# A change to a kernel

A Trainium2 kernel in raw Bass. Each change is traced through the code before it is run; then its result is given, and at the end why.

## The inputs

From the reference program:

~~~python
D_MODEL = 1024
BATCH = 1
SEQ = 512
DEPTH = 1
D_MIX = D_MODEL
D_A = D_MIX // 2
D_B = D_MIX - D_A
N_HEADS_A = 8
HEAD_DIM_A = D_A // N_HEADS_A
N_GROUPS_B = 8
GROUP_DIM_B = D_B // N_GROUPS_B
CHUNK = 128
CONV_WIDTH = 31
D_IN = 2 * D_A + 2 * D_B
D_FF = -(-8 * D_MODEL // (3 * 256)) * 256
N_MOD = 6
EPS = 1e-6
DEPTH_2 = 2
HEAD_DIM = 64
FOX_HEADS = 8
NSA_HEADS = 8
NSA_KV_GROUPS = 2
NSA_GROUP_SIZE = NSA_HEADS // NSA_KV_GROUPS
CMP_BLOCK = 32
CMP_STRIDE = 16
SLC_BLOCK = 64
N_SELECT = 16
WINDOW = 512
Q_BLOCK = 128
POOL_WINDOWS = (2, 4, 8, 16)
POOL_GROUP = D_MODEL // len(POOL_WINDOWS)
FFN_HIDDEN = -(-8 * D_MODEL // (3 * 256)) * 256
RMS_EPS = 1e-6
NEG_INF = -1e30
BIG = 1e30
N_EVEN = (DEPTH_2 + 1) // 2
N_ODD = DEPTH_2 // 2
MIX_WIDTH = (FOX_HEADS + NSA_HEADS) * HEAD_DIM
KV_DIM = NSA_KV_GROUPS * HEAD_DIM
IN_COLS = sum(IN_SIZES)
_drawn_inputs = setup_inputs
def setup_inputs(seed=0):
    out = dict(first_inputs(seed))
    for name, value in second_inputs(seed + 1).items():
        if name != "x":
            out[name + "_2"] = value
    return out
def setup_inputs(seed=0):
    import zlib
    import numpy as np
    out = dict(_drawn_inputs(seed))
    spreads = {}
    factors = {'b_in': 4.644, 'a_ln_g': 4.483, 'a_ln_b': 8.0, 'b_conv_b': 4.27, 'b_gn_b': 6.684}
    for name, (base, spread) in spreads.items():
        noise = np.random.default_rng([zlib.crc32(name.encode()), seed]).standard_normal(out[name].shape)
        drawn = base * np.exp(spread * noise) if base else spread * noise
        out[name] = __import__('jax').numpy.asarray(drawn.astype(out[name].dtype))
    for name, factor in factors.items():
        out[name] = (out[name] * factor).astype(out[name].dtype)
    return out
~~~

## The kernel

This version passes the check below. Parts that the changes do not touch are left out, as marked.

~~~python
from contextlib import ExitStack
import numpy as np
import concourse.bass as bass
from concourse import mybir
F32 = mybir.dt.float32
F32R = mybir.dt.float32r
ALU = mybir.AluOpType
ACT = mybir.ActivationFunctionType
P = 128
S = 512
D = 1024
C = D // P
TC = S // P
DA = D // 2
CA = DA // P
HA = 8
GB = 8
TAPS = 31
FF = 2816
CF = FF // P
KH = CF // 2
NH = 8
DH = 64
# ... lines 24 to 33 stand in the diff
for _n, _w in _SIZES:
    COL[_n] = _at
    _at += _w
NVEC = _at
ADA_N = 8
ADA_A = 2 * C
ADA_B = (ADA_N - 4) * C
# ... lines 41 to 45 left out
ROUND, N0, O0 = {}, {}, {}
# ... lines 47 to 49 left out
    ROUND[_n], N0[_n], O0[_n] = _r, _b, _o
# ... lines 51 to 53 left out
def build_program(nc, xT, vec, ada_w, w_in, w_out, ffi, ffo, ln_rows, ws, bs, att_w, att_out, bf, pe, w1, w2,
                  pool_w, f2i, f2o, outT):
    ctx = ExitStack()
    with ctx:
        def sb(name, shape, dt=F32):
            return ctx.enter_context(nc.sbuf_tensor(name, shape, dt))
# ... lines 60 to 65 left out
        HH = sb("h_hi", [P, C, S], F32R)
        with ExitStack() as sub:
            HS = sub.enter_context(nc.sbuf_tensor("h_scratch", [P, C, S], F32))
        HL = sb("h_lo", [P, C, S], F32R)
        TMP = sb("tmp", [P, 2, S])
        TMP2 = sb("tmp2", [P, 2, S])
        VEC = sb("vec_sb", [P, NVEC])
        MOD = sb("mod", [P, 64])
# ... lines 74 to 78 left out
        STAT = sb("stat", [P, 16])
        NHALF = sb("nhalf", [P, 4])
        ACC = TMP2[:, 0, :]
        DG = TMP2[:, 1, :]
        LX, LA, LE, NG = TMP[0:NH, 0, :], TMP[0:NH, 1, :], TMP2[0:NH, 0, :], TMP2[0:3 * NH, 1, :]
        PS = [ctx.enter_context(nc.psum_tensor(f"bank{i}", [P, S], F32)) for i in range(2)]
        QB = ctx.enter_context(nc.psum_tensor("bank23", [P, 2, S], F32))
        TB = ctx.enter_context(nc.psum_tensor("bank45", [P, 2, S], F32))
# ... lines 87 to 93 stand in the diff
            U = lb("u_act", [P, CA, S])
            V = lb("v_act", [P, CA, S])
            Y = lb("y_pad", [P, CA, S + TAPS])
            SIG = lb("sig", [P, S])
            CV = lb("conv", [P, CA, S])
            VT = lb("v_tok", [P, TC, DA])
            LNR = lb("ln_rows_sb", [P, 2, DA])
            WS = lb("ws_sb", [P, HA, P])
            BS = lb("bs_sb", [P, CA, P])
            YA = V
# ... lines 104 to 106 left out
            BN = lb("bn", [P, TC, 6])
            MV = lb("mv", [P, TC, 2])
            R32 = lb("r32", [P, 3, 32])
            AAC = lb("ada_acc", [P, 2, D])
            YP = lb("y_shifted", [P, 2, 4, S + 4 * (QUADS - 1)])
            WC = lb("conv_w_tiles", [P, 2, 4 * QUADS, 32])
            D32 = lb("eye32", [P, 32])
            AWB = lb("ada_w", [P, 4, D])
            R8 = SIG[0:GB, :]
        with ExitStack() as life:
# ... lines 117 to 120 left out
            AH = lb2("ao_hi", [P, C, S], F32R)
            AL = lb2("ao_lo", [P, C, S], F32R)
# ... lines 123 to 125 left out
            PT = lb2("p_t", [P, 2, 2 * S])
            FQ = [lb2(f"fq{i}", [P, S]) for i in range(2)]
            FK = [lb2(f"fk{i}", [P, S]) for i in range(2)]
            NQ = [lb2(f"nq{i}", [P, S]) for i in range(2)]
            KS = lb2("k_slc", [P, S])
            KW = lb2("k_win", [P, S])
            VF = lb2("vf", [P, S])
            VST = lb2("v_slc_tok", [P, TC, P])
            VWT = lb2("v_win_tok", [P, TC, P])
            FVT = lb2("fv_tok", [P, TC, P])
# ... lines 136 to 140 left out
            MSK = lb2("mask", [P, S])
# ... lines 142 to 151 left out
            ALB = lb2("alibi", [P, 2, S])
# ... lines 153 to 174 left out
        ev = [sem(f"bank{i}_evacuated") for i in range(2)]
        raw_used = sem("raw_block_used")
        ld_ada = [sem(f"ada_block_loaded{i}") for i in range(4)]
        ada_used = sem("ada_block_added")
# ... lines 179 to 181 left out
        ada_sum = sem("ada_vector_summed")
        ld_x, ld_vec, ld_ln, ld_ws, ld_bs, ld_att = (sem(n) for n in (
            "x_loaded", "vec_loaded", "ln_loaded", "ws_loaded", "bs_loaded", "att_const_loaded"))
        const_ready, pool_chain, c_ready, mod_ready = (sem(n) for n in (
# ... lines 186 to 194 left out
        n_sq = sem("norm_squares")
# ... lines 196 to 215 left out
        nj, at = {}, [0] * 6
        for q, (k, *counts) in enumerate(kinds):
            nj[k] = Norm(q + 1, at, counts[2])
            at = [a + b for a, b in zip(at, counts)]
        def split_hi(n, par, s, kc, rnd, first=False):
            nc.scalar.wait_ge(ld[s], 16 * (rnd + 1))
            if not first:
                nc.scalar.wait_ge(mm, n - 1)
            nc.scalar.activation(WH[par][:, 0:kc * P], RAW[s][:, 0:kc * P], ACT.Copy).then_inc(whi, 1)
        def split_lo(n, par, s, kc):
            nc.vector.wait_ge(whi, n + 1)
            nc.vector.tensor_tensor(WL[par][:, 0:kc * P], RAW[s][:, 0:kc * P],
                                    WH[par][:, 0:kc * P].bitcast(F32), ALU.subtract).then_inc(wlo, 1)
# ... lines 229 to 259 left out
        def block(n, par, kc, hi, lo, k0, bank, start, stop, ready=None, between=None):
            pe_ = nc.tensor
            pe_.wait_ge(wlo, n + 1)
            for k in range(kc):
                if ready is not None:
                    pe_.wait_ge(n_lo, ready + k + 1)
                w_h, w_l = WH[par][:, k * P:(k + 1) * P], WL[par][:, k * P:(k + 1) * P]
                pe_.matmul(bank[:, :], w_h, hi[:, k0 + k, :], start=start and k == 0, stop=False)
                pe_.matmul(bank[:, :], w_h, lo[:, k0 + k, :], start=False, stop=False)
                last = pe_.matmul(bank[:, :], w_l, hi[:, k0 + k, :], start=False, stop=stop and k == kc - 1)
                if between is not None and k < kc - 1:
                    between(k)
            last.then_inc(mm, 1)
# ... lines 273 to 318 left out
        def pe_sum(nj_):
            nc.tensor.wait_ge(n_acc, nj_.acc_end)
            for i in range(TC):
                m = nc.tensor.matmul(NS[:, i:i + 1], ACC[:, i * P:(i + 1) * P], ONE[:, 0:1], start=True, stop=True)
            m.then_inc(n_used, 1)
        def pe_bcast(nj_, bank=None):
            nc.tensor.wait_ge(n_dg, nj_.count)
            nc.tensor.matmul((RB if bank is None else bank)[:, :], ONE[:, :], DG, start=True, stop=True).then_inc(n_rb, 1)
# ... lines 327 to 337 left out
        def dve_mean(nj_, width):
            nc.vector.wait_ge(n_used, nj_.used + 1)
            nc.vector.tensor_scalar(STAT[:, 0:4], NS[:, 0:4], 1.0 / width, EPS, ALU.mult, ALU.add).then_inc(n_ms, 1)
        def dve_diag(nj_, width, mean=True):
            if mean:
                dve_mean(nj_, width)
            diag(nj_, 4)
# ... lines 345 to 368 left out
        def sq_p1(k):
            return (U if k < CA else V)[:, k % CA, :]
        def sq_m(k):
            return M[:, k, :]
        def act_squares(nj_, K, src, ready, dst):
            for k in range(K):
                ready(k)
                nc.scalar.activation(dst(k), src(k), ACT.Square).then_inc(n_sq, 1)
# ... lines 377 to 383 left out
        def act_parts(nj_, K, k0=0, shift=None):
            for k in range(K):
# ... lines 386 to 388 left out
                else:
                    nc.scalar.activation(HH[:, k0 + k, :], TMP[:, k % 2, :], ACT.Identity,
                                         bias=shift(k)).then_inc(n_hi, 1)
# ... lines 392 to 411 left out
        def vcol(name, k):
            return VEC[:, COL[name] + k:COL[name] + k + 1]
# ... lines 414 to 455 left out
        def dve_add_normed(nj_, xs):
            nc.vector.wait_ge(n_rb, nj_.count)
            def add(k):
# ... lines 459 to 516 left out
        def dve_ffi_scaled(name, s, g, t, rq):
# ... lines 518 to 522 left out
            else:
                nc.vector.wait_ge(s["silu"], j + 1)
                nc.vector.wait_ge(wlo, N0[name] + 4 * g + t + 2)
                nc.vector.tensor_tensor(TMP2[:, t // 2, :], TMP[:, t // 2, :], PS[1][:, :],
                                        ALU.mult).then_inc(ev[1], 1)
                nc.vector.wait_ge(ev[1], O0[name] // 2 + j + 1)
                nc.vector.tensor_tensor(TMP2[:, t // 2, :], TMP2[:, t // 2, :], RQ, ALU.mult).then_inc(s["hid"], 1)
                nc.vector.wait_ge(s["hid_hi"], j + 1)
                nc.vector.tensor_tensor(FL[:, bass.ds(j, 1), :], TMP2[:, t // 2:t // 2 + 1, :],
                                        FH[:, bass.ds(j, 1), :].bitcast(F32), ALU.subtract).then_inc(s["hid_lo"], 1)
        def dve_ffi(name, s, g, t):
            j, o = 2 * g + t // 2, O0[name] // 2 + 2 * g + t // 2
            if t % 2 == 1:
                nc.vector.wait_ge(mm, N0[name] + 4 * g + t + 1)
                nc.vector.wait_ge(ev[0], o + 1)
                nc.vector.wait_ge(wlo, N0[name] + 4 * g + t + 2)
                nc.vector.tensor_tensor(TMP2[:, t // 2, :], TMP[:, t // 2, :], PS[1][:, :],
                                        ALU.mult).then_inc(ev[1], 1)
                nc.vector.wait_ge(s["hid_hi"], j + 1)
# ... lines 542 to 548 stand in the diff
            "vcf", "vct", "vctc", "vt", "vtc")}
        a6 = {k: sem("a6_" + k) for k in (
            "sel", "stg", "fvt", "fvc", "qk", "sc", "cs", "ex", "cm", "rc", "nm", "tr", "pt", "pv", "oh", "ol")}
        p10 = {k: sem("p10_" + k) for k in ("u", "z", "cs", "d", "e", "h", "in", "inv")}
# ... lines 553 to 561 left out
        def _(sp):
            sp.dma_start(VEC[:, :], vec).then_inc(ld_vec, 16)
            def load(s, src, width):
                sp.dma_start(RAW[s][:, 0:width], src).then_inc(ld[s], 16)
# ... lines 566 to 569 left out
            sp.dma_start(X[:, :, :], xT).then_inc(ld_x, 16)
            with sp.Fori(1, 4) as r:
                for s in range(4):
                    sp.wait_ge(raw_used, 4 * (r - 1) + s + 1)
                    load(s, ada_block(4 * r + s), D)
            def load_ada(i, src):
                sp.dma_start(AWB[:, i % 4, :], src).then_inc(ld_ada[i % 4], 16)
            for s in range(4):
                sp.wait_ge(raw_used, ADA_A - 3 + s)
                load(s, w_in[s], D)
# ... lines 580 to 599 stand in the diff
                    for h in range(HA):
                        half = h % 2
                        sp.dma_start(BS[64 * half:64 * half + 64, h // 2, :], bs[h:h + 1, :].to_broadcast([64, P])).then_inc(ld_bs, 16)
# ... lines 603 to 613 stand in the diff
                        sp.wait_ge(wlo, N0[name] + 4 * g + s - 3)
                        load(s, src[bass.ds(base + 4 * g + s, 1), :, :].rearrange("a p n -> (a p) n"), width)
            stream("ffi0", ffi, C * P)
            stream("ffo0", ffo, KH * P)
# ... lines 618 to 622 left out
            for s in range(4):
                sp.wait_ge(wlo, N0["ffi2"] - 3 + s)
                load(s, pool_w[s], 4 * P)
            for s in range(4):
                sp.wait_ge(raw_used, ADA_A + s + 1)
# ... lines 628 to 630 left out
            for k in range(C):
                sp.wait_ge(xs[4], k + 1)
# ... lines 633 to 635 left out
        def _(pool):
# ... lines 637 to 656 left out
            chain(pool.memset(Y[:, :, S + TAPS - 1:S + TAPS], 0.0))
            chain(pool.tensor_tensor(D32[:, :], IDN[:, 0:32], IDN[:, 32:64], ALU.add))
            for t in (2, 3):
                chain(pool.tensor_tensor(D32[:, :], D32[:, :], IDN[:, 32 * t:32 * t + 32], ALU.add))
            pool.memset(ONE[:, :], 1.0).then_inc(const_ready, 1)
            for b in range(2):
                pool.sem_inc(ev[b], 1)
            pool_sum(nj["n1"], C, sq_p1)
# ... lines 665 to 678 stand in the diff
                               pattern=[[0, HA], [1, P]], channel_multiplier=-1).then_inc(const_ready, 1)
            pool.wait_ge(j1["msv"], 1)
            pool.tensor_tensor(STAT[:, 12:16], STAT[:, 8:12], NHALF[:, :], ALU.pow).then_inc(j1["rsv"], 1)
            for q, sq in (("nb", lambda k: Y[:, k, 0:S]), ("na", sq_p1)):
                pool_sum(nj[q], CA, sq)
                pool_rsqrt(nj[q])
            pool_rsqrt(nj["n2"])
            pool.wait_ge(ada_sum, 6)
# ... lines 687 to 736 left out
            for r, q in (("r1", "q1"), ("r2", "q2")):
# ... lines 738 to 746 left out
                if q == "q2":
                    for k in range(C):
# ... lines 749 to 752 left out
                        pool.tensor_tensor(PTM[:, k % 2, :], PCS[:, k % 2, 16:], PCS[:, k % 2, 16 - w:16 - w + S],
                                           ALU.subtract).then_inc(p10["e"], 1)
# ... lines 755 to 758 left out
        def _(pe_):
            def ada_sums(j, bank, sem_, count):
                pe_.wait_ge(sem_, count)
                for k in range(C):
                    acc = (AAC[:, j % 2, :] if j < ADA_N - 2 else LACC[:, j - ADA_N + 2, :])[:, k * P:(k + 1) * P]
                    m = pe_.matmul(bank[:, C * j + k:C * j + k + 1], acc, ONE[:, 0:1],
                                   start=True, stop=True)
                m.then_inc(ada_sum, 1)
            pe_.wait_ge(const_ready, 1)
            pe_sum(nj["n1"])
# ... lines 769 to 781 stand in the diff
                            pe_.wait_ge(wlo, n + 1)
                        pe_.wait_ge(n_lo, ready + step + 1)
                        m = part(0, order[step], step)
                        if step == C - 1:
                            m.then_inc(mm, 1)
                    if step >= LAG:
                        if step == LAG:
                            pe_.wait_ge(ev[1], bank_count)
                            pe_.wait_ge(wlo, n + 2)
# ... lines 791 to 818 stand in the diff
                pe_.wait_ge(j1["rc"], 1)
                for i in range(TC):
                    m = pe_.transpose(NS[0:GB, i * P:(i + 1) * P], R32[:, 2, 8 * i:8 * i + 8], IDN[:, :])
                m.then_inc(j1["r8t"], 1)
            def group_scale(c):
# ... lines 824 to 835 stand in the diff
                        m = pe_.transpose((PS[2], PS[3], PS[4], PS[7])[i][:, c * P:(c + 1) * P],
                                          V[:, c, i * P:(i + 1) * P], IDN[:, :])
                    m.then_inc(j1["vt"], 1)
            def spatial(c):
                if c == 0:
                    pe_.wait_ge(const_ready, 2)
                    pe_.wait_ge(j1["ln"], TC)
                if c >= 2:
                    pe_.wait_ge(j1["ya1"], c - 1)
                for i in range(TC):
                    for h in range(2):
                        m = pe_.matmul(PS[2 + c % 2][64 * h:64 * h + 64, i * P:(i + 1) * P],
# ... lines 848 to 886 stand in the diff
            pe_phase("ffi0", HH, HL, nj["n2"].lo)
            for j in range(2):
                ada_sums(ADA_N - 2 + j, PS[5], late_used, C * (j + 1))
            pe_down("ffo0", ff[0]["hid_lo"])
            pe_sum(nj["nf"])
            pe_bcast(nj["nf"])
            pe_sum(nj["q0"])
            pe_bcast(nj["q0"])
            def lin(name, g, t, ready=None, between=None):
                pe_.wait_ge(ev[t % 2], O0[name] // 2 + 2 * g + t // 2)
# ... lines 897 to 900 left out
            pe_.wait_ge(ev[1], O0["att5"] // 2 + 1)
# ... lines 902 to 923 left out
            def lin_step(name, j, k, first=None, last=None):
                t, n = j % 2, N0[name] + j
                hi, lo = (AH, AL) if name == "att_out" else (HH, HL)
# ... lines 927 to 960 left out
            def qk(it, x):
# ... lines 962 to 977 left out
                else:
                    L = (i + 1) * P
# ... lines 980 to 989 left out
            def turn(it, x):
                kind, i = PAIRS[x]
                X_ = NP_ * it + x
# ... lines 993 to 1008 left out
            def pv(it, x):
                kind, i = PAIRS[x]
                X_ = NP_ * it + x
# ... lines 1012 to 1024 left out
                else:
                    vt = {"fox": FVT, "slc": VST, "win": VWT}[kind]
# ... lines 1027 to 1091 left out
            pe_sum(nj["r4"])
            pe_bcast(nj["r4"])
        @blk.scalar
        def _(act):
            act.wait_ge(ld_vec, 16)
            act.activation(CACT[:, :], VEC[:, COL["c"]:COL["c"] + C], ACT.Silu).then_inc(c_ready, 1)
            act.wait_ge(ld_x, 16)
            act_squares(nj["n1"], C, lambda k: X[:, k, :], lambda k: None, sq_p1)
# ... lines 1100 to 1134 stand in the diff
                if n < 8:
                    if n % 2 == 0:
                        act.activation(V[:, c, :], PS[0][:, :], ACT.Identity, bias=vcol("b_in", n)).then_inc(ev[0], 1)
                    else:
                        if c >= 1:
                            act.wait_ge(j1["y"], c)
                        act.activation(SIG[:, :], PS[1][:, :], ACT.Sigmoid, bias=vcol("b_in", n)).then_inc(ev[1], 1)
                elif n < 12:
                    if n == 8:
                        act.wait_ge(j1["y"], CA)
# ... lines 1145 to 1154 stand in the diff
                         lambda g, t: act_gated(nj["n2"], "w_out", 4 * g + t, t % 2, 2 * g + t // 2))
            act_parts(nj["n2"], C, shift=lambda k: MOD[:, 24 + k:25 + k])
            phase_splits("ffi0", act, act_step, lambda g, t: act_ffi("ffi0", ff[0], g, t))
            phase_splits("ffo0", act, act_step,
                         lambda g, t: act_gated(nj["nf"], "ffo0", 2 * g + t // 2, t // 2, g) if t % 2 else None)
            act_squares(nj["q0"], C, lambda k: X[:, k, :], lambda k: act.wait_ge(xs[0], k + 1), sq_m)
            act_parts(nj["q0"], C)
            def evac5(g, t):
                act.wait_ge(mm, N0["att5"] + 4 * g + t + 1)
                bank, b = PS[t % 2], t % 2
                if (g, t) == (0, 0):
                    act.wait_ge(ld_small, 16 * 3)
                    act.activation(LX, bank[0:NH, :], ACT.Identity, bias=BF[:, 0:1]).then_inc(ev[b], 1)
# ... lines 1168 to 1170 left out
                    act.activation(LA, LE, ACT.Ln, bias=1.0).then_inc(a5["lnx"], 1)
# ... lines 1172 to 1204 left out
            def att_block(j):
# ... lines 1206 to 1208 left out
                dst = (FQ[j // 4 % 2], FK[j // 4 % 2], VF, NQ[j // 4 % 2])[t]
                act.activation(dst[:, :], PS[t % 2][:, :], ACT.Copy, scale=(1.0, 0.125)[t in (0, 3)]).then_inc(ev[t % 2], 1)
            def take(it, x):
                kind, i = PAIRS[x]
                X_ = NP_ * it + x
# ... lines 1214 to 1217 left out
                dst = PT[0:rows, X_ % 2, :].rearrange("p (h s) -> p h s", h=2)
                act.activation(dst[:, :, 0:L], TB[0:rows, :, 0:L], ACT.Copy).then_inc(a6["pt"], 1)
            def exp(it, x):
                kind, i = PAIRS[x]
                X_ = NP_ * it + x
# ... lines 1223 to 1227 left out
                else:
                    L = (i + 1) * P
# ... lines 1230 to 1293 left out
        def _(dve):
# ... lines 1295 to 1309 left out
            dve.wait_ge(ada_sum, 2)
            dve.tensor_tensor(MOD[:, 0:16], PS[5][:, 0:16], VEC[:, COL["ada_b"]:COL["ada_b"] + 16], ALU.add).then_inc(mod_ready, 2)
            dve.wait_ge(mod_ready, 2)
# ... lines 1313 to 1315 left out
            gain(0, 8, "norm1").then_inc(mod_ready, 1)
            dve.wait_ge(mod_ready, 3)
            dve_parts(nj["n1"], C, lambda k: X[:, k, :], lambda k: GS[:, 0, k:k + 1], shift=lambda k: MOD[:, k:k + 1],
                      between=lambda k: split_lo(1, 1, 1, C) if k == 1 else None)
            def ada_add(i):
                j, k = divmod(i, C)
                dve.wait_ge(ld_ada[i % 4], 16 * (i // 4 + 1))
                if i:
                    dve.wait_ge(ada_used, i)
                if k == 0:
                    dve.wait_ge(ada_sum, j + 1)
                    dve.tensor_scalar(AAC[:, j % 2, :], AWB[:, i % 4, :], CACT[:, 0:1], None, ALU.mult).then_inc(ada_used, 1)
                else:
# ... lines 1329 to 1390 stand in the diff
            dve_parts(nj["nb"], CA, lambda k: CV[:, k, :], lambda k: vcol("on_b", k), k0=CA, bank=PS[4], between=mean_a)
# ... lines 1392 to 1407 stand in the diff
            dve_diag(nj["n2"], D, mean=False)
            dve.wait_ge(mod_ready, 7)
            dve_parts(nj["n2"], C, lambda k: X[:, k, :], lambda k: GS[:, 1, k:k + 1],
                      shift=lambda k: MOD[:, 24 + k:25 + k])
            dve.wait_ge(ada_sum, 6)
            dve.tensor_tensor(MOD[:, 40:48], PS[5][:, 40:48], VEC[:, COL["ada_b"] + 40:COL["ada_b"] + 48], ALU.add).then_inc(mod_ready, 1)
            phase_splits("ffi0", dve, dve_step, lambda g, t: dve_ffi("ffi0", ff[0], g, t))
            dve.wait_ge(ff[0]["hid_lo"], CF)
            dve.wait_ge(ada_sum, ADA_N)
            dve.tensor_tensor(MOD[:, 48:64], PS[5][:, 48:64], VEC[:, COL["ada_b"] + 48:COL["ada_b"] + 64], ALU.add).then_inc(mod_ready, 1)
            dve.wait_ge(mod_ready, 9)
            gain(2, 56, "normf").then_inc(mod_ready, 1)
            dve.wait_ge(mod_ready, 10)
# ... lines 1421 to 1488 left out
            def score(it, x):
                kind, i = PAIRS[x]
                X_ = NP_ * it + x
# ... lines 1492 to 1508 left out
                else:
                    L = (i + 1) * P
                    for half in range(2):
                        bias = MSK[:, S - L:S] if kind == "fox" else ALB[:, half, S - L:S]
# ... lines 1513 to 1515 left out
            def norm(it, x):
                kind, i = PAIRS[x]
                X_ = NP_ * it + x
# ... lines 1519 to 1539 left out
                else:
                    L = (i + 1) * P
# ... lines 1542 to 1593 left out
                dve.scalar_tensor_tensor(PUT[:, k, :], X[:, k, :], vcol("norm_g2", 32 + k), RB2[:, :], ALU.mult,
                                         ALU.mult).then_inc(p10["u"], 1)
# ... lines 1596 to 1636 left out
def _cols(v):
    return v.reshape(-1, P).T
def _layout(a):
    w = a["w_in"][0]
    u, v, val, gate = (_blocks(w[:, i * DA:(i + 1) * DA]) for i in range(4))
    order = [x for c in range(CA) for x in (val[c:c + 1], gate[c:c + 1])] + [v, u]
    b = _cols(a["b_in"][0])
    bu, bv, bval, bgate = (b[:, 4 * i:4 * i + 4] for i in range(4))
# ... lines 1645 to 1650 stand in the diff
        _cols(a["out_norm_a_g"][0]), _cols(a["out_norm_b_g"][0]), _cols(a["norm_g_2"].reshape(-1)),
        _cols(a["pool_scale_2"][0])], axis=1)
    f = _blocks(a["w_ffn_in"][0])
    gu = lambda g_, u_: np.stack([g_, u_], axis=1).reshape(2 * CF, P, D)
# ... lines 1655 to 1657 left out
    pad = lambda m: np.concatenate([m, np.zeros((D, P - m.shape[1]), m.dtype)], axis=1)
# ... lines 1659 to 1691 left out
~~~

## The check

Each version is built for the chip and then run in the instruction-level simulator with its race detector on. The run must end, and the outputs must be finite and agree with the reference within bounds. A version can fail by a data race, a semaphore race, a deadlock, NaN or inf, wrong values, a read of memory that it has not written, or a refusal by the build. The simulator fills memory that was never written with NaN and refuses most reads of bytes that still belong to an earlier tile.

## Change 1, to the kernel above

~~~diff
--- before.py
+++ after.py
@@ -24,10 +24,13 @@
 NCMP = (S // 16) - 1
 CMPB = 32
 QUADS = 8
+TAP_STEPS = {n: 6 if n < 4 else 5 for n in range(2, 8)}
+ADA_STEPS = [2, 2, 1, 1, 1, 1, 1, 1, 2, 2, 2, 2, 2, 0, 0, 0] + [2, 2, 2, 2, 1, 1, 1, 1]
+CHUNKS = (1, 0, 2, 3)
 EPS = 1e-6
 NEG = -1e30
 _SIZES = [("c", 8), ("ada_b", 64), ("norm1", 8), ("norm2", 8), ("normf", 8), ("b_in", 16), ("gn_g", 4),
-          ("gn_b", 4), ("conv_b", 4), ("conv_w", 4 * 32), ("on_a", 4), ("on_b", 4), ("norm_g2", 64),
+          ("gn_b", 4), ("conv_b", 4), ("conv_w", 4 * 32), ("conv_1", TAPS), ("on_a", 4), ("on_b", 4), ("norm_g2", 64),
           ("pool_s", 8)]
 COL = {}
 _at = 0
@@ -87,7 +90,7 @@
         PS += [QB[:, 0, :], QB[:, 1, :], TB[:, 0, :], TB[:, 1, :]]
         PS += [ctx.enter_context(nc.psum_tensor(f"bank{i}", [P, S], F32)) for i in (6, 7)]
         NS, RB, RB2 = PS[6], PS[7], PS[5]
-        PAD = sb("pad_to_row", [P, 20])
+        PAD = sb("pad_to_row", [P, 21])
         with ExitStack() as life:
             def lb(name, shape, dt=F32):
                 return life.enter_context(nc.sbuf_tensor(name, shape, dt))
@@ -542,7 +545,7 @@
                 nc.vector.tensor_tensor(FL[:, bass.ds(j, 1), :], TMP2[:, t // 2:t // 2 + 1, :],
                                         FH[:, bass.ds(j, 1), :].bitcast(F32), ALU.subtract).then_inc(s["hid_lo"], 1)
         j1 = {k: sem("p1_" + k) for k in (
-            "y", "yp0", "yp1", "wc", "cv", "vt", "vtc", "bn", "bna", "msv", "rsv", "ln1", "ln", "conv", "gm", "xc", "sq", "var", "v32", "sd", "rc",
+            "y", "yp0", "yp1", "wc", "cv", "tap", "vt", "vtc", "bn", "bna", "msv", "rsv", "ln1", "ln", "conv", "gm", "xc", "sq", "var", "v32", "sd", "rc",
             "r8t", "r8", "gb", "gx", "yb", "sp", "ya1", "ya")}
         a5 = {k: sem("a5_" + k) for k in (
             "xf", "abs", "ex", "lnx", "lf", "cs", "cr", "ctc", "ngt", "ngc", "hc", "g0", "g1t", "g1", "kc2", "kcf",
@@ -580,20 +583,26 @@
                 load_ada(s, ada_w[ADA_A + s])
             def shifted(c):
                 sp.wait_ge(j1["y"], c + 1)
-                if c >= 2:
-                    sp.wait_ge(j1["conv"], c - 1)
+                if c == 3:
+                    sp.wait_ge(j1["conv"], 1)
                 for t in range(4):
                     for g in range(4):
-                        sp.dma_start(YP[32 * t:32 * t + 32, c % 2, g, :],
-                                     Y[32 * g:32 * g + 32, c, t:t + S + 4 * (QUADS - 1)]).then_inc(j1[f"yp{c % 2}"], 16)
+                        sp.dma_start(YP[32 * t:32 * t + 32, (c - 1) % 2, g, :],
+                                     Y[32 * g:32 * g + 32, c, t:t + S + 4 * (QUADS - 1)]).then_inc(j1[f"yp{(c - 1) % 2}"], 16)
+            loaded = [4]
+            def ada_loads(end):
+                while loaded[0] < end:
+                    i = loaded[0]
+                    sp.wait_ge(ada_used, i - 3)
+                    load_ada(i, ada_w[ADA_A + i])
+                    loaded[0] += 1
             for n in range(12):
                 sp.wait_ge(wlo, n + 1)
                 load(n % 4, w_in[n + 4], D)
-                if n in (2, 4, 6, 8):
+                if n in (4, 6, 8):
                     shifted(n // 2 - 1)
-                for i in (2 * n + 4, 2 * n + 5):
-                    sp.wait_ge(ada_used, i - 3)
-                    load_ada(i, ada_w[ADA_A + i])
+                if n:
+                    ada_loads(sum(ADA_STEPS[:n]) + 4)
                 if n == 3:
                     sp.dma_start(LNR[:, :, :], ln_rows.rearrange("(o a) n -> o a n", o=1).to_broadcast([P, 2, DA])).then_inc(ld_ln, 16)
                     sp.dma_start(WS[:, :, :], ws).then_inc(ld_ws, 16)
@@ -603,11 +612,11 @@
             for t in range(4):
                 sp.wait_ge(wlo, 13 + t)
                 load(t, w_out[t], C * P)
+                ada_loads(sum(ADA_STEPS[:12 + t]) + 4)
             for t in range(4):
                 sp.wait_ge(wlo, N0["w_out"] + t + 1)
                 load(t, w_out[4 + t], C * P)
-                sp.wait_ge(ada_used, 25 + t)
-                load_ada(28 + t, ada_w[ADA_A + 28 + t])
+                ada_loads(min(sum(ADA_STEPS[:17 + t]) + 4, ADA_B))
             def stream(name, src, width, base=0, first=0):
                 with sp.Fori(first, G[name]) as g:
                     for s in range(4):
@@ -665,14 +674,14 @@
             pool_rsqrt(nj["n1"])
             def conv_tiles(c):
                 w = VEC[:, COL["conv_w"] + 32 * c:COL["conv_w"] + 32 * c + 32]
-                pool.tensor_tensor(WC[:, c % 2, :, :],
+                pool.tensor_tensor(WC[:, (c - 1) % 2, :, :],
                                    w.rearrange("p (a b) -> p a b", b=1).to_broadcast([P, 32, 32]),
                                    D32[:, :].rearrange("p (a b) -> p a b", a=1).to_broadcast([P, 32, 32]),
                                    ALU.mult).then_inc(j1["wc"], 1)
             pool.wait_ge(ld_vec, 16)
-            for c in range(CA):
-                if c >= 2:
-                    pool.wait_ge(j1["conv"], c - 1)
+            for c in range(1, CA):
+                if c == 3:
+                    pool.wait_ge(j1["conv"], 1)
                 conv_tiles(c)
             pool.wait_ge(ld_ws, 16)
             pool.affine_select(out=WS[:, :, :], in_=WS[:, :, :], compare_op=ALU.is_ge, fill=0.0, base=0,
@@ -769,13 +778,15 @@
             ada_sums(0, PS[5], raw_used, C)
             pe_bcast(nj["n1"])
             ada_sums(1, PS[5], raw_used, 2 * C)
-            def first_two(n, bank_count, order, ready):
+            def first_two(n, bank_count, order, ready, at=None):
                 def part(t, k, e):
                     w_h, w_l = WH[t][:, k * P:(k + 1) * P], WL[t][:, k * P:(k + 1) * P]
                     pe_.matmul(PS[t][:, :], w_h, HH[:, k, :], start=e == 0, stop=False)
                     pe_.matmul(PS[t][:, :], w_h, HL[:, k, :], start=False, stop=False)
                     return pe_.matmul(PS[t][:, :], w_l, HH[:, k, :], start=False, stop=e == C - 1)
                 for step in range(C + LAG):
+                    if at is not None:
+                        at(step)
                     if step < C:
                         if step == 0:
                             pe_.wait_ge(ev[0], bank_count)
@@ -791,28 +802,33 @@
                         m = part(1, order[step - LAG], step - LAG)
                 m.then_inc(mm, 1)
             def group_bank(c):
-                return PS[4] if c % 2 == 0 else PS[7]
+                return PS[4] if c in (0, 3) else PS[7]
             def conv(c):
-                pe_.wait_ge(j1[f"yp{c % 2}"], 256 * (c // 2 + 1))
-                pe_.wait_ge(j1["wc"], c + 1)
-                if c >= 2:
-                    pe_.wait_ge(j1["cv"], c - 1)
+                pe_.wait_ge(j1[f"yp{(c - 1) % 2}"], 256 * ((c - 1) // 2 + 1))
+                pe_.wait_ge(j1["wc"], c)
+                if c == 3:
+                    pe_.wait_ge(j1["cv"], 1)
                 for m_ in range(QUADS):
                     for g in range(4):
-                        m = pe_.matmul(PS[2 + c % 2][32 * g:32 * g + 32, :], WC[:, c % 2, QUADS * g + m_, :],
-                                       YP[:, c % 2, g, 4 * m_:4 * m_ + S], start=m_ == 0, stop=m_ == QUADS - 1)
+                        m = pe_.matmul(PS[2 + (c - 1) % 2][32 * g:32 * g + 32, :], WC[:, (c - 1) % 2, QUADS * g + m_, :],
+                                       YP[:, (c - 1) % 2, g, 4 * m_:4 * m_ + S], start=m_ == 0, stop=m_ == QUADS - 1)
                 m.then_inc(j1["conv"], 1)
-            def group_mean(c):
-                pe_.wait_ge(j1["cv"], c + 1)
-                if c == 1:
+            def group_mean(e):
+                c = CHUNKS[e]
+                if c:
+                    pe_.wait_ge(j1["cv"], c)
+                else:
+                    pe_.wait_ge(j1["tap"], TAPS + 1)
+                if e == 0:
                     pe_.wait_ge(n_t, nj["n1"].t + C)
-                if c >= 2:
-                    pe_.wait_ge(j1["xc"], c - 1)
+                if e >= 2:
+                    pe_.wait_ge(j1["xc"], e - 1)
                 pe_.matmul(group_bank(c)[:, :], GD[:, :], CV[:, c, :], start=True, stop=True).then_inc(j1["gm"], 1)
-            def group_var(c):
-                pe_.wait_ge(j1["sq"], c + 1)
+            def group_var(e):
+                c = CHUNKS[e]
+                pe_.wait_ge(j1["sq"], e + 1)
                 for i in range(TC):
-                    m = pe_.matmul(NS[:, 8 * i + 2 * c:8 * i + 2 * c + 2], TMP[:, c % 2, i * P:(i + 1) * P],
+                    m = pe_.matmul(NS[:, 8 * i + 2 * c:8 * i + 2 * c + 2], TMP[:, e % 2, i * P:(i + 1) * P],
                                    GSEL[:, :], start=True, stop=True)
                 m.then_inc(j1["var"], 1)
             def group_turn():
@@ -824,12 +840,12 @@
                 pe_.wait_ge(j1["r8"], 1)
                 pe_.wait_ge(j1["vtc"], TC)
                 if c >= 2:
-                    pe_.wait_ge(j1["gx"], c - 1)
+                    pe_.wait_ge(j1["gx"], 2)
                 pe_.matmul(group_bank(c)[:, :], SELG[:, c, :], R8[:, :], start=True, stop=True).then_inc(j1["gb"], 1)
             def v_tokens():
                 pe_.wait_ge(ev[0], 7)
                 pe_.wait_ge(ev[1], 7)
-                pe_.wait_ge(j1["cv"], CA)
+                pe_.wait_ge(j1["cv"], CA - 1)
                 pe_.wait_ge(j1["xc"], CA)
                 for i in range(TC):
                     for c in range(CA):
@@ -848,39 +864,45 @@
                                        VT[:, i, (2 * c + h) * 64:(2 * c + h + 1) * 64], WS[:, 2 * c + h, :],
                                        start=True, stop=True)
                 m.then_inc(j1["sp"], 1)
+            def inside(n, k):
+                if n == 12 and k == 4:
+                    v_tokens()
+                if n == 12 and k == 6:
+                    group_turn()
+                if n == 14 and k in (2, 6):
+                    spatial(k // 4 * 2)
+                    spatial(k // 4 * 2 + 1)
+                if n == 15 and k == 5:
+                    pe_sum(nj["nb"])
             first_two(0, 1, range(C), nj["n1"].lo)
             for n in range(2, 16):
                 pe_.wait_ge(ev[n % 2], n // 2 + 1)
-                block(n, n % 2, C, HH, HL, 0, PS[n % 2], True, True)
-                if n in (3, 5, 7, 9):
+                block(n, n % 2, C, HH, HL, 0, PS[n % 2], True, True, None, lambda k: inside(n, k))
+                if n in (5, 7, 9):
                     conv((n - 3) // 2)
-                if n in (4, 6, 8, 10):
-                    group_mean((n - 4) // 2)
-                if n in (5, 7, 9, 11):
-                    group_var((n - 5) // 2)
-                if n in (5, 9, 13):
-                    j = n // 4 + 1
+                for e in {6: (0,), 8: (1, 2), 10: (3,)}.get(n, ()):
+                    group_mean(e)
+                for e in {7: (0,), 9: (1, 2), 11: (3,)}.get(n, ()):
+                    group_var(e)
+                if n in (7, 13):
+                    j = 2 + n // 13
                     ada_sums(j, PS[5], ada_used, C * (j - 1))
-                if n == 12:
-                    group_turn()
-                    v_tokens()
-                if n in (13, 14):
-                    group_scale(2 * (n - 13))
-                    group_scale(2 * (n - 13) + 1)
-                if n == 14:
-                    spatial(0)
-                    spatial(1)
-            spatial(2)
-            spatial(3)
-            pe_sum(nj["nb"])
+                if n in (12, 13):
+                    group_scale(2 * (n - 12))
+                    group_scale(2 * (n - 12) + 1)
             pe_.wait_ge(j1["gx"], CA)
             pe_bcast(nj["nb"], PS[4])
-            pe_sum(nj["na"])
-            pe_bcast(nj["na"])
-            first_two(N0["w_out"], O0["w_out"] // 2, (4, 5, 6, 7, 0, 1, 2, 3), nj["nb"].lo)
+            def other_half(step):
+                if step == 3:
+                    pe_sum(nj["na"])
+                if step == 4:
+                    pe_bcast(nj["na"])
+            first_two(N0["w_out"], O0["w_out"] // 2, (4, 5, 6, 7, 0, 1, 2, 3), nj["nb"].lo, other_half)
             for n in range(2, C):
                 pe_.wait_ge(ev[n % 2], O0["w_out"] // 2 + n // 2)
                 block(N0["w_out"] + n, n % 2, C, HH, HL, 0, PS[n % 2], True, True)
+                if n == 6:
+                    ada_sums(4, PS[5], ada_used, C * 3)
             pe_sum(nj["n2"])
             pe_bcast(nj["n2"])
             ada_sums(5, PS[5], ada_used, C * 4)
@@ -1100,35 +1122,39 @@
             split_hi(0, 0, 0, C, R_P1, first=True)
             split_hi(1, 1, 1, C, R_P1, first=True)
             act_parts(nj["n1"], C, shift=lambda k: MOD[:, k:k + 1])
-            def before_block(n):
-                if n in (4, 6, 8, 10):
-                    c = (n - 4) // 2
-                    act.wait_ge(j1["conv"], c + 1)
-                    act.activation(CV[:, c, :], PS[2 + c % 2][:, :], ACT.Identity, bias=vcol("conv_b", c)).then_inc(j1["cv"], 1)
-                if n in (5, 7, 9, 11):
-                    c = (n - 5) // 2
-                    act.wait_ge(j1["xc"], c + 1)
-                    if c >= 2:
-                        act.wait_ge(j1["var"], c - 1)
-                    act.activation(TMP[:, c % 2, :], CV[:, c, :], ACT.Square).then_inc(j1["sq"], 1)
-                if n == 12:
-                    act.wait_ge(j1["v32"], 1)
-                    act.activation(R32[:, 1, :], R32[:, 0, :], ACT.Sqrt).then_inc(j1["sd"], 1)
-                if n == 13:
-                    act.wait_ge(j1["r8t"], 1)
-                    act.activation(R8[:, :], NS[0:GB, :], ACT.Copy).then_inc(j1["r8"], 1)
-                    for i in range(TC):
-                        act.wait_ge(j1["vt"], i + 1)
-                        act.activation(VT[:, i, :], (PS[2], PS[3], PS[4], PS[7])[i][:, :], ACT.Copy).then_inc(j1["vtc"], 1)
             def group_silu(c):
                 act.wait_ge(j1["gx"], c + 1)
                 act.activation(CV[:, c, :], CV[:, c, :], ACT.Silu, bias=vcol("gn_b", c),
                                scale=vcol("gn_g", c)).then_inc(j1["yb"], 1)
+            def before_block(n):
+                if n in (6, 8, 10):
+                    c = (n - 4) // 2
+                    act.wait_ge(j1["conv"], c)
+                    act.activation(CV[:, c, :], PS[2 + (c - 1) % 2][:, :], ACT.Identity, bias=vcol("conv_b", c)).then_inc(j1["cv"], 1)
+                for e in {7: (0,), 9: (1, 2), 11: (3,)}.get(n, ()):
+                    act.wait_ge(j1["xc"], e + 1)
+                    if e >= 2:
+                        act.wait_ge(j1["var"], e - 1)
+                    act.activation(TMP[:, e % 2, :], CV[:, CHUNKS[e], :], ACT.Square).then_inc(j1["sq"], 1)
+                if n == 12:
+                    act.wait_ge(j1["v32"], 1)
+                    act.activation(R32[:, 1, :], R32[:, 0, :], ACT.Sqrt).then_inc(j1["sd"], 1)
+                    for i in range(TC):
+                        act.wait_ge(j1["vt"], i + 1)
+                        act.activation(VT[:, i, :], (PS[2], PS[3], PS[4], PS[7])[i][:, :], ACT.Copy).then_inc(j1["vtc"], 1)
+                    act.wait_ge(j1["r8t"], 1)
+                    act.activation(R8[:, :], NS[0:GB, :], ACT.Copy).then_inc(j1["r8"], 1)
+                if n == 14:
+                    for c in range(CA):
+                        group_silu(c)
+                    act_squares(nj["nb"], CA, lambda k: CV[:, k, :], lambda k: act.wait_ge(j1["yb"], k + 1), lambda k: Y[:, k, 0:S])
+                if n == 15:
+                    act_squares(nj["na"], 3, lambda k: YA[:, k, :], lambda k: act.wait_ge(j1["ya"], k + 1), sq_p1)
             for n in range(16):
                 before_block(n)
                 if n < 14:
                     split_hi(n + 2, n % 2, (n + 2) % 4, C, R_P1 + (n + 2) // 4)
-                else:
+                elif n == 14:
                     split_hi(n + 2, n % 2, n - 14, C, ROUND["w_out"])
                 act.wait_ge(mm, n + 1)
                 b, c = n % 2, n // 2
@@ -1145,10 +1171,9 @@
                     act.activation(V[:, n - 8, :], PS[b][:, :], ACT.Gelu, bias=vcol("b_in", n)).then_inc(ev[b], 1)
                 else:
                     act.activation(U[:, n - 12, :], PS[b][:, :], ACT.Gelu, bias=vcol("b_in", n)).then_inc(ev[b], 1)
-            for c in range(CA):
-                group_silu(c)
-            act_squares(nj["nb"], CA, lambda k: CV[:, k, :], lambda k: act.wait_ge(j1["yb"], k + 1), lambda k: Y[:, k, 0:S])
-            act_squares(nj["na"], CA, lambda k: YA[:, k, :], lambda k: act.wait_ge(j1["ya"], k + 1), sq_p1)
+            act.wait_ge(j1["ya"], CA)
+            act.activation(sq_p1(3), YA[:, 3, :], ACT.Square).then_inc(n_sq, 1)
+            split_hi(17, 1, 1, C, ROUND["w_out"])
             act_parts(nj["nb"], CA, k0=CA)
             act_parts(nj["na"], CA)
             phase_splits("w_out", act, act_step,
@@ -1329,62 +1354,102 @@
                     dve.scalar_tensor_tensor(AAC[:, j % 2, :], AWB[:, i % 4, :], CACT[:, k:k + 1], AAC[:, j % 2, :],
                                              ALU.mult, ALU.add).then_inc(ada_used, 1)
             def group_bank(c):
-                return PS[4] if c % 2 == 0 else PS[7]
+                return PS[4] if c in (0, 3) else PS[7]
+            def tap(k):
+                w = VEC[:, COL["conv_1"] + k:COL["conv_1"] + k + 1]
+                dst = CV[:, 0, :] if k % 2 == 0 else ACC
+                if k >= 2:
+                    dve.wait_ge(j1["tap"], k - (1 if k < TAPS else 0))
+                if k == 0:
+                    ins = dve.tensor_scalar(dst, Y[:, 0, 0:S], w, vcol("conv_b", 0), ALU.mult, ALU.add)
+                elif k == 1:
+                    ins = dve.tensor_scalar(dst, Y[:, 0, 1:1 + S], w, None, ALU.mult)
+                elif k < TAPS:
+                    ins = dve.scalar_tensor_tensor(dst, Y[:, 0, k:k + S], w, dst, ALU.mult, ALU.add)
+                else:
+                    ins = dve.tensor_tensor(CV[:, 0, :], CV[:, 0, :], ACC, ALU.add)
+                ins.then_inc(j1["tap"], 1)
+            def tokens_normed():
+                for i in range(TC):
+                    dve.wait_ge(j1["vtc"], i + 1)
+                    dve.bn_stats(BN[:, i, :], VT[:, i, :]).then_inc(j1["bn"], 1)
+                for i in range(TC):
+                    dve.wait_ge(j1["bn"], i + 1)
+                    dve.bn_aggr(MV[:, i, :], BN[:, i, :]).then_inc(j1["bna"], 1)
+                dve.wait_ge(j1["bna"], TC)
+                dve.tensor_scalar(STAT[:, 8:12], MV[:, :, 1], EPS, None, ALU.add).then_inc(j1["msv"], 1)
+                dve.wait_ge(ld_ln, 16)
+                for i in range(TC):
+                    dve.scalar_tensor_tensor(VT[:, i, :], VT[:, i, :], MV[:, i, 0:1], LNR[:, 0, :], ALU.subtract,
+                                             ALU.mult).then_inc(j1["ln1"], 1)
+            def tokens_scaled():
+                dve.wait_ge(j1["rsv"], 1)
+                for i in range(TC):
+                    dve.wait_ge(j1["ln1"], i + 1)
+                    dve.scalar_tensor_tensor(VT[:, i, :], VT[:, i, :], STAT[:, 12 + i:13 + i], LNR[:, 1, :], ALU.mult,
+                                             ALU.add).then_inc(j1["ln"], 1)
+            def mixed(c):
+                dve.wait_ge(j1["sp"], c + 1)
+                dve.tensor_tensor(YA[:, c, :].rearrange("p (i t) -> p i t", i=TC),
+                                  PS[2 + c % 2][:, :].rearrange("p (i t) -> p i t", i=TC),
+                                  BS[:, c:c + 1, :].to_broadcast([P, TC, P]), ALU.add).then_inc(j1["ya1"], 1)
+            def gated(c):
+                dve.wait_ge(j1["ya1"], c + 1)
+                dve.wait_ge(ev[c % 2], 8 + c // 2)
+                dve.tensor_tensor(YA[:, c, :], YA[:, c, :], U[:, c, :], ALU.mult).then_inc(j1["ya"], 1)
+            taps_done, ada_done = [0], [0]
+            def ada_step(n):
+                for _ in range(ADA_STEPS[n]):
+                    ada_add(ada_done[0])
+                    ada_done[0] += 1
             def group_mult(c):
                 dve.wait_ge(j1["gb"], c + 1)
                 dve.tensor_tensor(CV[:, c, :], CV[:, c, :], group_bank(c)[:, :], ALU.mult).then_inc(j1["gx"], 1)
             for n in range(16):
-                if n in (5, 7, 9, 11):
-                    c = (n - 5) // 2
-                    dve.wait_ge(j1["gm"], c + 1)
+                for e in {7: (0,), 9: (1, 2), 11: (3,)}.get(n, ()):
+                    c = CHUNKS[e]
+                    dve.wait_ge(j1["gm"], e + 1)
                     dve.tensor_tensor(CV[:, c, :], CV[:, c, :], group_bank(c)[:, :], ALU.subtract).then_inc(j1["xc"], 1)
                 if n == 12:
                     dve.wait_ge(j1["var"], CA)
                     dve.tensor_scalar(R32[:, 0, :], NS[:, 0:32], EPS, None, ALU.add).then_inc(j1["v32"], 1)
                     dve.wait_ge(j1["sd"], 1)
                     dve.reciprocal(R32[:, 2, :], R32[:, 1, :]).then_inc(j1["rc"], 1)
-                if n in (14, 15):
-                    group_mult(2 * (n - 14))
-                    group_mult(2 * (n - 14) + 1)
+                    tokens_normed()
+                if n == 13:
+                    tokens_scaled()
+                    group_mult(0)
+                    group_mult(1)
+                if n == 14:
+                    group_mult(2)
+                    group_mult(3)
+                    dve.wait_ge(ld_bs, 16 * HA)
+                    mixed(0)
+                    mixed(1)
+                    gated(0)
+                    gated(1)
+                    mixed(2)
+                    mixed(3)
+                if n == 15:
+                    gated(2)
                 if n < 14:
                     split_lo(n + 2, n % 2, (n + 2) % 4, C)
-                else:
-                    split_lo(n + 2, n % 2, n - 14, C)
+                elif n == 14:
+                    split_lo(16, 0, 0, C)
                 if n < 8 and n % 2:
                     c = n // 2
                     dve.wait_ge(ev[1], c + 2)
                     dve.tensor_tensor(Y[:, c, TAPS - 1:TAPS - 1 + S], V[:, c, :], SIG[:, :], ALU.mult).then_inc(j1["y"], 1)
-                if n < 12:
-                    ada_add(2 * n)
-                    ada_add(2 * n + 1)
-                if n == 13:
-                    for i in range(TC):
-                        dve.wait_ge(j1["vtc"], i + 1)
-                        dve.bn_stats(BN[:, i, :], VT[:, i, :]).then_inc(j1["bn"], 1)
-                    for i in range(TC):
-                        dve.wait_ge(j1["bn"], i + 1)
-                        dve.bn_aggr(MV[:, i, :], BN[:, i, :]).then_inc(j1["bna"], 1)
-                    dve.wait_ge(j1["bna"], TC)
-                    dve.tensor_scalar(STAT[:, 8:12], MV[:, :, 1], EPS, None, ALU.add).then_inc(j1["msv"], 1)
-                    dve.wait_ge(ld_ln, 16)
-                    for i in range(TC):
-                        dve.scalar_tensor_tensor(VT[:, i, :], VT[:, i, :], MV[:, i, 0:1], LNR[:, 0, :], ALU.subtract,
-                                                 ALU.mult).then_inc(j1["ln1"], 1)
-                    dve.wait_ge(j1["rsv"], 1)
-                    for i in range(TC):
-                        dve.wait_ge(j1["ln1"], i + 1)
-                        dve.scalar_tensor_tensor(VT[:, i, :], VT[:, i, :], STAT[:, 12 + i:13 + i], LNR[:, 1, :], ALU.mult,
-                                                 ALU.add).then_inc(j1["ln"], 1)
-            dve.wait_ge(ld_bs, 16 * HA)
-            for c in range(CA):
-                dve.wait_ge(j1["sp"], c + 1)
-                dve.tensor_tensor(YA[:, c, :].rearrange("p (i t) -> p i t", i=TC),
-                                  PS[2 + c % 2][:, :].rearrange("p (i t) -> p i t", i=TC),
-                                  BS[:, c:c + 1, :].to_broadcast([P, TC, P]), ALU.add).then_inc(j1["ya1"], 1)
-                dve.wait_ge(j1["ya1"], c + 1)
-                dve.wait_ge(ev[c % 2], 8 + c // 2)
-                dve.tensor_tensor(YA[:, c, :], YA[:, c, :], U[:, c, :], ALU.mult).then_inc(j1["ya"], 1)
-            dve_diag(nj["nb"], DA)
+                    if c == 0:
+                        dve.wait_ge(j1["y"], 1)
+                for _ in range(TAP_STEPS.get(n, 0)):
+                    tap(taps_done[0])
+                    taps_done[0] += 1
+                ada_step(n)
+            dve_mean(nj["nb"], DA)
+            gated(3)
+            split_lo(17, 1, 1, C)
+            dve_diag(nj["nb"], DA, mean=False)
             def mean_a(k):
                 if k == 1:
                     dve_mean(nj["na"], DA)
@@ -1392,16 +1457,17 @@
             dve_diag(nj["na"], DA, mean=False)
             dve_parts(nj["na"], CA, lambda k: YA[:, k, :], lambda k: vcol("on_a", k))
             dve_clear_acc(nj["n2"])
-            dve.wait_ge(ada_sum, 5)
-            dve.tensor_tensor(MOD[:, 16:40], PS[5][:, 16:40], VEC[:, COL["ada_b"] + 16:COL["ada_b"] + 40], ALU.add).then_inc(mod_ready, 1)
+            dve.wait_ge(ada_sum, 3)
+            dve.tensor_tensor(MOD[:, 16:24], PS[5][:, 16:24], VEC[:, COL["ada_b"] + 16:COL["ada_b"] + 24], ALU.add).then_inc(mod_ready, 1)
             dve.tensor_tensor(PG[:, :], VEC[:, COL["pool_s"]:COL["pool_s"] + C],
                               VEC[:, COL["norm_g2"] + 40:COL["norm_g2"] + 48], ALU.mult).then_inc(mod_ready, 1)
             dve.wait_ge(mod_ready, 5)
             for n in range(C):
                 split_lo(N0["w_out"] + n + 2, n % 2, (n + 2) % 4, C)
                 dve_gated(nj["n2"], "w_out", (n, N0["w_out"] + n + 1), n % 2, 16)
-                ada_add(24 + n)
-            dve.sem_inc(mod_ready, 1)
+                ada_step(16 + n)
+            dve.wait_ge(ada_sum, 5)
+            dve.tensor_tensor(MOD[:, 24:40], PS[5][:, 24:40], VEC[:, COL["ada_b"] + 24:COL["ada_b"] + 40], ALU.add).then_inc(mod_ready, 1)
             dve_mean(nj["n2"], D)
             dve.wait_ge(mod_ready, 6)
             gain(1, 32, "norm2").then_inc(mod_ready, 1)
@@ -1645,6 +1711,7 @@
     b_cols = [x for c in range(CA) for x in (bval[:, c:c + 1], bgate[:, c:c + 1])] + [bv, bu]
     taps = np.concatenate([a["b_conv_w"][0], np.zeros((4 * QUADS - TAPS, DA), a["b_conv_w"].dtype)])
     conv = taps.reshape(QUADS, 4, CA, 4, 32).transpose(1, 4, 2, 3, 0).reshape(P, CA * 4 * QUADS)
+    conv = np.concatenate([conv, a["b_conv_w"][0][:, :P].T], axis=1)
     vec = np.concatenate([
         _cols(a["c"][0]), _cols(a["ada_b"][0]), _cols(a["ada_f_b"]), _cols(a["norm1_g"][0]), _cols(a["norm2_g"][0]),
         _cols(a["norm_f_g"]), *b_cols, _cols(a["b_gn_g"][0]), _cols(a["b_gn_b"][0]), _cols(a["b_conv_b"][0]), conv,
~~~

### Trace

1. Hunks in order:
- Constants: TAP_STEPS, ADA_STEPS, CHUNKS; VEC gains `conv_1` (31 columns), and PAD goes from 20 to 21.
- Semaphore `tap` is added.
- SP: `shifted` serves chunks 1-3 only, on YP slot (c-1)%2; ada loads follow ADA_STEPS.
- Pool: WC tiles for chunks 1-3.
- PE: `first_two` gains `at`; conv, group_mean, group_var and group_scale are re-indexed; `inside` runs work within blocks 12, 14, 15; `other_half` moves `pe_sum`/`pe_bcast` of `na` into `first_two`; ada_sums move.
- ACT: chunk order; silu and squares move to n=14, 15; `split_hi(17)` comes after the loop.
- DVE: taps of chunk 0 into CV[:,0] and ACC; the token norm is split over n=12 and n=13; mixed and gated(0) to gated(2) move into the loop; `dve_mean(nb)`, gated(3) and `split_lo(17)` follow it; MOD[16:40] is written in two parts.
- Layout: 31 columns appended to `conv`.

2. Space and layout. VEC grows 31 columns and PAD grows 1, so 128 bytes per partition. The host block is `b_conv_w[0][:, :P].T`, [128,31], placed directly after the 128 conv_w columns, matching `_SIZES`. These agree.

3. Taps. TAP_STEPS gives 6+6+5·4 = 32 calls, k=0..31. Tap 2 waits tap>=1 (tap 0 done); tap 3 waits 2; tap 16 waits 15 (tap 14 done); tap 31 waits 31, so both sums are complete. Highest column read: 30+512 = 542, below 543. Y data starts at column 30, so tap k reads Y[s+k], the same sum as index 4m+t in the matmul form. The bias is added once, at k=0. Y[:,0] is written at n=1, then `dve.wait_ge(j1["y"], 1)` covers the same-engine read. Is ACC still being read by `pe_sum(n1)`? `dve_mean` waits n_used, so that read is over. Operands are SBUF fp32 with [P,1] scalars, legal on VectorE.

4. Conv chunks 1-3. Slots are 0,1,0. `conv` waits yp0>=256, yp1>=256, yp0>=512; each chunk posts 16 DMAs × 16 = 256, and chunk 3's are issued after conv>=1. WC counts 1,2,3 match `wait_ge(j1["wc"], c)`. Banks PS[2],PS[3],PS[2]; chunk 3 waits cv>=1. Evacuations at ACT n=6,8,10 wait conv 1,2,3, incremented at PE n=5,7,9. No gap.

5. Group means. e=0,1,2,3 use chunks 1,0,2,3 and banks PS7,PS4,PS7,PS4. e=2 waits xc>=1 and e=3 waits xc>=2, each the previous reader of its bank. Chunk 0 waits tap>=32, given at DVE n=7, before PE n=8. PS7 was RB, and e=0 waits n_t. Variance uses TMP[:, e%2] on both ACT and PE, with var>=e-1 before reuse.

6. Ada work. Sums of ADA_STEPS: 8 after n=5, 16 after n=10, 20 after n=12, 24 after 17, 32 at the end. PE needs 8 at n=7, 16 at n=13, 24 at w_out n=6. i=16 (DVE n=11) waits ada_sum>=3, from PE n=7; i=24 (n=18) waits 4, from PE n=13. Load i waits ada_used>=i-3, freeing its slot; SP reaches 20, 24, then 26, 28, 30, 32. The read of PS5 into MOD[24:40] waits ada_sum>=5, and `ada_sums(5)` follows a bcast whose diagonal comes later on DVE, so PS5 is not shared in time. mod_ready still reaches 6.

7. Block 12. Can the inserted work lock? At k=4 `v_tokens` needs ev[0]>=7 (ACT n=10) and ev[1]>=7 (n=11). At k=6 `group_turn` needs rc, from DVE n=12, which needs ACT's sd, issued before ACT waits for vt. ACT's `split_hi(14)` needs mm 13 only after those. It proceeds. `group_scale` 0 and 1 wait vtc>=4, so PS4 and PS7 are free; 2 and 3 wait gx>=2.

8. Blocks 14 and 15. At k=2 spatial(0), (1) need ln>=4 from DVE n=13. DVE n=14 runs mixed(0), mixed(1), which release spatial(2), (3) at k=6, before its `split_lo(16)`. Silu at ACT n=14 needs gx 4, which DVE supplies first. `pe_sum(nb)` at n=15, k=5 needs squares made at ACT n=14. Gated(2) needs ev[0]>=9 (n=14), and gated(3) ev[1]>=9 (n=15). ACT then passes ya>=4 and makes `split_hi(17)` with mm>=16, which DVE's `split_lo(17)` follows.

9. The `nb`/`na` hand-over. DVE program: diag(nb), then `dve_parts(nj["nb"], CA, ..., between=mean_a)`, where `mean_a` at k==1 calls `dve_mean(nj["na"], DA)`, whose first line is `nc.vector.wait_ge(n_used, nj_.used + 1)`. That increment for `na` comes only from `pe_sum(nj["na"])`. Formerly PE issued it straight after `pe_bcast(nj["nb"], PS[4])`, before any wait on nb's n_lo. Now it is in `other_half`, called as `at(step)` with step 3.

10. Can PE reach step 3? Steps 0, 1, 2 come first, and each runs `pe_.wait_ge(n_lo, ready + step + 1)` with ready = nb.lo: 1, 2, 3 parts. Step 2 needs the third low part. On DVE, the hook for k=1 is met when at most parts 0 and 1 would be made; part 2 stands behind the blocked `wait_ge(n_used, ...)` in the same in-order stream. So PE waits for n_lo = nb.lo+3, and DVE waits for `pe_sum(na)`. Does another engine supply either? The low parts are subtracted on DVE, and the printed n_used increment is PE's. Neither supplies the other.

11. What is unseen: the body of `dve_parts` is left out, so the exact place of `between(k)` is not printed. With K=4, TMP holding two slots and the hook named by k, calling it for k=1 after three low parts would require an offset that no printed line suggests. For n1 the same form, `if k == 1`, places `split_lo(1)` early.

12. Weighing: the counts, banks and slots of steps 3-8 close on printed waits. Steps 9-10 give a cycle independent of timing: DVE in the mean of `na`, PE in step 2 of the w_out `first_two`. Its one uncertainty is the hidden hook position. The forecast is a run that never ends.

Verdict before the run: it deadlocks (chance of passing: 14 in 100).

### Result

The version deadlocked.

~~~text
DeadlockException: Deadlock detected!
simulate(): machine quiescent with 60 timeline(s) still parked — deadlock:
  core 0 I-1792: parked on SemWait { wait: SyncWait { sync_type: semaphore, id: 144, ant_name: Some("normed_chunk_lo"), wait_mode: sem_ge_imm, wait_value: Some(10), wait_reg: None }, receive_overhead_ns: 29 }
  core 0 I-258: parked on SemWait { wait: SyncWait { sync_type: semaphore, id: 114, ant_name: Some("ada_block_added"), wait_mode: sem_ge_imm, wait_value: Some(21), wait_reg: None }, receive_overhead_ns: 0 }
  core 0 I-5320: parked on SemWait { wait: SyncWait { sync_type: semaphore, id: 142, ant_name: Some("normed_chunk"), wait_mode: sem_ge_imm, wait_value: Some(11), wait_reg: None }, receive_overhead_ns: 8 }
~~~

## Trying a fix

Steps 9 and 10 found this cycle. `normed_chunk_lo` >= 10 is nb's base 8 plus 2, so PE stands at `step` 1, one earlier than step 10 said: `mean_a` blocks DVE before the second low part. `pe_sum(nj["na"])` must precede that wait; `at(1)` does.

~~~diff
--- before.py
+++ after.py
@@ -894,5 +894,5 @@
             pe_bcast(nj["nb"], PS[4])
             def other_half(step):
-                if step == 3:
+                if step == 1:
                     pe_sum(nj["na"])
                 if step == 4:
~~~

At `step` 1 the hook runs before the parked wait. Its `n_acc` count needs squares that ACT issues before `act_parts(nj["nb"])`, so no low part is owed. `NS` is free because nb's diagonal was awaited. The broadcast at `step` 4 follows all four nb low parts, which DVE finishes before na's diagonal. The remaining risk is a race that the deadlock hid in the moved `ada` sums or in left-out lines; it is moderate. Chance of passing: 77 in 100.

The patched version passed the check.

The passing run confirms that issuing `pe_sum(nj["na"])` at `step` 1 ends the cycle and that no race showed behind it; the patched version was not run on a chip. The patch cures the fault. It gives up two of the three steps by which the sum was delayed, and PE now waits for na's squares before step 1's matmuls; `pe_bcast(nj["na"])` keeps its place.

## Why change 1 failed

The rule is from the code: two in-order streams each wait for an increment queued behind the other's wait. The kernel before the change had `pe_sum(nj["na"])` ahead of `first_two`, so none of that loop's `n_lo` waits stood before it. A chip would hang too (not run): the Trainium skill's "Debugging Trainium Hangs" names unsatisfiable semaphore waits as a cause.

The trace in hindsight. The forecast was right, and steps 9 and 10 decided it with the true pair of engines.

Step 10 is false in "PE waits for n_lo = nb.lo+3". Step 2 does need the third low part, but PE never gets there: it stops one step earlier, on nb.lo+2. Step 12 repeats the slip: "PE in step 2".

Step 3 is false in "Highest column read: 30+512 = 542"; the last column is 30+511 = 541, still inside.

Steps 10 to 12 rested on the unprinted body of `dve_parts`. The printed message shows PE's wait but not DVE's; that `mean_a` holds DVE before the second low part is inferred from PE's wait value, and the patched run bears it out. The patched version passes with only the step number changed, so the check found no second fault in the rest of the change, which steps 3 to 8 had traced.

To carry over. When a matmul reduction that another engine awaits is moved inside a loop gated on that engine's output, count how many outputs the engine delivers before its wait, and check that the reduction is issued before the first loop wait above that count.
